# A change to a kernel

A Trainium2 kernel in raw Bass. Each change is traced through the code before it is run; then its result is given, and at the end why.

## The inputs

From the reference program:

~~~python
D_MODEL = 1024
BATCH = 1
SEQ = 512
DEPTH = 2
N_MIXERS = 2
N_MLA = (DEPTH + 1) // 2
N_HGRN = DEPTH // 2
MLA_HEADS = 8
MLA_Q_LORA = 512
MLA_KV_LORA = 256
MLA_NOPE = 128
MLA_ROPE = 64
MLA_V = 128
ROPE_BASE = 10000.0
ATTN_BLOCK = 128
HGRN_HEADS = 8
HGRN_DK = D_MODEL // HGRN_HEADS
HGRN_DV = D_MODEL // HGRN_HEADS
HGRN_CHUNK = 32
D_FF = 4 * D_MODEL
EPS = 1e-6
CHUNK = 64
Q_BLOCK = 128
A_HEADS = 8
A_LAT = 128
IDX_HEADS = 8
IDX_DIM = 64
TOPK_MAX = 256
A_Q_COLS = A_HEADS * A_LAT
A_IN_COLS = A_Q_COLS + A_LAT + IDX_HEADS * IDX_DIM + IDX_DIM + IDX_HEADS
B_HEADS = D_MODEL // 256
B_DK = D_MODEL // B_HEADS
B_DV = 2 * B_DK
B_IN_COLS = 2 * D_MODEL + 2 * (B_HEADS * B_DV)
D_FF_2 = 2816
CONV_W = 3
N_A = (DEPTH + N_MIXERS - 1) // N_MIXERS
N_B = DEPTH // N_MIXERS
_drawn_inputs = setup_inputs
def setup_inputs(seed=0):
    out = dict(first_inputs(seed))
    for name, value in second_inputs(seed + 1).items():
        if name != "x":
            out[name + "_2"] = value
    return out
def setup_inputs(seed=0):
    import zlib
    import numpy as np
    out = dict(_drawn_inputs(seed))
    spreads = {}
    factors = {'hgrn_lb_logits': 7.977,
     'norm_mix_g_2': 3.666,
     'norm_ffn_g_2': 5.184,
     'a_q_g_2': 8.0,
     'a_k_g_2': 8.0,
     'a_iq_g_2': 8.0,
     'a_ik_g_2': 8.0,
     'b_out_g_2': 8.0,
     'f_conv_b_2': 8.0}
    for name, (base, spread) in spreads.items():
        noise = np.random.default_rng([zlib.crc32(name.encode()), seed]).standard_normal(out[name].shape)
        drawn = base * np.exp(spread * noise) if base else spread * noise
        out[name] = __import__('jax').numpy.asarray(drawn.astype(out[name].dtype))
    for name, factor in factors.items():
        out[name] = (out[name] * factor).astype(out[name].dtype)
    return out
~~~

## The kernel

This version passes the check below. Parts that the changes do not touch are left out, as marked.

~~~python
from contextlib import ExitStack
import numpy as np
import concourse.bass as bass
from concourse import mybir
F32 = mybir.dt.float32
F32R = mybir.dt.float32r
I32 = mybir.dt.int32
ALU = mybir.AluOpType
ACT = mybir.ActivationFunctionType
P = 128
T = 512
TB = T // P
D = 1024
DC = D // P
RING = 4
# ... lines 16 to 22 left out
HG_HEADS, HG_CHUNK = 8, 32
HG_N = T // HG_CHUNK
HG_G = P // HG_CHUNK
DSA_HEADS, DSA_LAT, IDX_HEADS, IDX_DIM = 8, 128, 8, 64
# ... lines 27 to 67 left out
class Signal:
    def __init__(self, sem, per=1, credit=0):
        self.sem, self.per, self.credit = sem, per, credit
    def at(self, j, i=0):
        return self.sem, i * self.per + (j + 1 + self.credit)
class Slab:
    def __init__(self, kc, units, parts, across=False):
        self.kc, self.units, self.parts, self.across = kc, units, parts, across
        self.loads = len(parts(0))
class Stage:
    def __init__(self, before, turns, slabs):
        self.turns, self.slabs = turns, slabs
        self.per = sum(s.units for s in slabs)
        assert turns == 1 or (self.per % RING == 0 and len(slabs) % 2 == 0)
        self.base = before.end if before else 0
        self.end = self.base + turns * self.per
        self.slab_base = before.slab_end if before else 0
        self.slab_end = self.slab_base + turns * len(slabs)
        self.loads_base = before.loads_end if before else [0, 0]
        self.loads_per = [0, 0]
        self.first, at = [], 0
        self.loaded_at = []
        for q, s in enumerate(slabs):
            self.first.append(at)
            at += s.units
            self.loads_per[self.slot(q)] += s.loads
            self.loaded_at.append(self.loads_per[self.slot(q)])
        self.loads_end = [b + turns * n for b, n in zip(self.loads_base, self.loads_per)]
        self.before_last = before.slabs[-1].units if before else 0
# ... lines 97 to 112 left out
        last = min(self.before_last, self.slabs[-1].units) if self.turns > 1 else self.before_last
        return i * self.per + self.base - last
def turns(eng, n, body):
# ... lines 116 to 127 left out
def program(nc, x, positions, norm_gains, mla_w_in, mla_q_norm, mla_kv_norm, mla_w_uq, mla_w_ukv, mla_w_o, hgrn_w_in,
# ... lines 129 to 131 left out
    with ExitStack() as ctx:
# ... lines 133 to 136 left out
        def signal(name, per=1, credit=0):
            return Signal(sem(name), per, credit)
# ... lines 139 to 141 left out
        def shared(name, per=1, turns=1):
            s, used = shared_sems.get(name) or (sem(name), 0)
            shared_sems[name] = s, used + per * turns
            return Signal(s, per, used)
        def tile(t, c, width=T):
            return t[:, bass.ds(c * width, width)]
# ... lines 148 to 154 left out
        F = sb("F", 20 * T)
# ... lines 156 to 159 left out
        ident, ones, ones_half = tab["ident"], tab["ones"], tab["ones_half"]
        inv_freq, rope_sign, eps = (tab["small"][:, k:k + 1] for k in range(3))
# ... lines 162 to 170 left out
        iqk_gain = sb("iqk_gain", 1)
# ... lines 172 to 175 left out
        sq = [tile(F, 0), tile(F, 1)]
        log_ms, rstd = tile(F, 2), tile(F, 3)
        tmp = [tile(F, 4), tile(F, 5)]
        psum = [ctx.enter_context(nc.psum_tensor(f"proj{b}", [P, T], F32)) for b in range(RING)]
        aux = [ctx.enter_context(nc.psum_tensor(f"aux{b}", [P, T], F32)) for b in range(4)]
# ... lines 181 to 184 left out
        at = 0
# ... lines 186 to 199 left out
        for name, src in (("dsa_iq", a_iq_g_2), ("dsa_ik", a_ik_g_2)):
# ... lines 201 to 262 left out
        KEYS = (3, 4, 9, 10)
# ... lines 264 to 320 left out
        bank_free = [sem(f"bank_free{b}") for b in range(RING)]
        def raw_view(slot, s):
            if s.across:
                return raw[slot][:, 0:s.kc * T].rearrange("p (k n) -> p k n", k=s.kc)
# ... lines 325 to 327 left out
        FIRST_TABLES = ("small", "ident", "ones")
        FIRST_IN, TABLES_IN = 16 * (1 + len(FIRST_TABLES)), 16 * (len(TABLE_WIDTH) - len(FIRST_TABLES) + 1)
        stored = sem("stored")
        turned = signal("turned")
        x_turned, h_ready = signal("x_turned"), signal("h_ready")
        sq_ready, sq_used = signal("sq_ready"), signal("sq_used")
        log_ready, rstd_ready = signal("log_ready"), signal("rstd_ready")
        setup = signal("setup")
        lb_exp = signal("lb_exp")
        setup_lb_diff = (sem("lb_diff"), 1)
        def log_and_exp(act):
# ... lines 339 to 362 stand in the diff
                if c == 0:
                    pe.wait_ge(log_ready.sem, self.gbase)
# ... lines 365 to 371 stand in the diff
                if n > 0:
                    act.wait_ge(rstd_ready.sem, i * self.gper + n)
                act.wait_ge(sq_used.sem, i * self.per + self.base + (g + 1) * self.chunks)
                act.activation(log_ms, self.bank[:], ACT.Ln, bias=eps, scale=1.0 / self.size).then_inc(log_ready.sem, 1)
                act.wait_ge(log_ready.sem, i * self.gper + n + 1)
                if users is not None:
                    act.wait_ge(*users)
                act.activation(to, log_ms, ACT.Exp, scale=-0.5).then_inc(rstd_ready.sem, 1)
            def ready(self, g=0, i=0):
                return rstd_ready.sem, i * self.gper + self.gbase + g + 1
        class AddedNorm(Norm):
            def __init__(self, chunks, total, tiles=None, load=False):
                super().__init__(chunks)
                self.total, self.running, self.tiles, self.load = total, aux[1][:], tiles or sq, load
            def square(self, act, src, c):
                n = len(self.tiles)
                if c == 0 and self.tiles is sq and self.load:
                    log_and_exp(act)
                if self.base > 0 and c == 0:
                    act.wait_ge(sq_used.sem, self.base)
                if c > n:
                    act.wait_ge(sq_used.sem, self.base + c - n)
                act.activation(self.tiles[c % n] if c else self.running, src, ACT.Square).then_inc(sq_ready.sem, 1)
                if c == self.chunks - 1 and self.tiles is not sq and self.load:
                    log_and_exp(act)
            def add(self, dve, c):
                dve.wait_ge(sq_ready.sem, self.base + c + 1)
                if c >= 2:
                    dve.wait_ge(sq_used.sem, self.base + c - 1)
                dve.tensor_tensor(self.running if c < self.chunks - 1 else self.total, self.running,
                                  self.tiles[c % len(self.tiles)], ALU.add).then_inc(sq_used.sem, 1)
            def sum(self, pe):
                if self.gbase > 0:
                    pe.wait_ge(log_ready.sem, self.gbase)
                pe.wait_ge(sq_used.sem, self.base + self.chunks - 1)
                pe.matmul(self.bank[:], ones[:], self.total, start=True, stop=True).then_inc(sq_used.sem, 1)
        class LastDirect(AddedNorm):
            def add(self, dve, c):
                dve.wait_ge(sq_ready.sem, self.base + c + 1)
                if c >= 2:
                    dve.wait_ge(sq_used.sem, self.base + c - 1)
                dve.tensor_tensor(self.running if c < self.chunks - 2 else self.total, self.running,
                                  self.tiles[c % len(self.tiles)], ALU.add).then_inc(sq_used.sem, 1)
            def sum(self, pe):
                if self.gbase > 0:
                    pe.wait_ge(log_ready.sem, self.gbase)
                pe.wait_ge(sq_used.sem, self.base + self.chunks - 2)
                pe.matmul(self.bank[:], ones[:], self.total, start=True, stop=False).then_inc(sq_used.sem, 1)
                pe.wait_ge(sq_ready.sem, self.base + self.chunks)
                pe.matmul(self.bank[:], ones[:], self.tiles[(self.chunks - 1) % len(self.tiles)], start=False,
                          stop=True).then_inc(sq_used.sem, 1)
        class RoundedSum(Norm):
            def __init__(self, turns, size, total, high, low, one):
                super().__init__(RET_DV // P, turns=turns, size=size)
                self.total, self.running = total, aux[1][:]
                self.high, self.low, self.one = high, low, one
                self.high_ready, self.low_ready = shared("sum_high", 1, turns), shared("sum_low", 1, turns)
            def square(self, act, src, c, i):
                if c == 0:
                    act.wait_ge(sq_used.sem, i * self.per + self.base)
                if c == 3:
                    act.wait_ge(sq_used.sem, i * self.per + self.base + 1)
                act.activation(sq[c % 2] if c else self.running, src, ACT.Square).then_inc(sq_ready.sem, 1)
            def add(self, dve, c, i, final):
                dve.wait_ge(sq_ready.sem, i * self.per + self.base + c + 1)
                if c >= 2:
                    dve.wait_ge(sq_used.sem, i * self.per + self.base + c - 1)
                dve.tensor_tensor(self.total if c == final else self.running, self.running, sq[c % 2],
                                  ALU.add).then_inc(sq_used.sem, 1)
            def round(self, act, i):
                act.wait_ge(sq_used.sem, i * self.per + self.base + 3)
                act.copy(self.high, self.total).then_inc(self.high_ready.sem, 1)
            def rest(self, dve, i):
                dve.wait_ge(*self.high_ready.at(0, i))
                dve.tensor_tensor(self.low, self.total, self.high.bitcast(F32), ALU.subtract).then_inc(self.low_ready.sem, 1)
            def sum(self, pe, i):
                pe.wait_ge(log_ready.sem, i * self.gper + self.gbase)
                pe.wait_ge(*self.low_ready.at(0, i))
                pe.matmul(self.bank[:], self.one, self.high, start=True, stop=False)
                pe.matmul(self.bank[:], self.one, self.low, start=False, stop=True).then_inc(sq_used.sem, 1)
            def sum_at_once(self, pe, i):
                pe.wait_ge(log_ready.sem, i * self.gper + self.gbase)
                pe.wait_ge(sq_used.sem, i * self.per + self.base + 2)
                pe.matmul(self.bank[:], ones[:], self.total, start=True, stop=False).then_inc(sq_used.sem, 1)
                pe.wait_ge(sq_ready.sem, i * self.per + self.base + 4)
                pe.matmul(self.bank[:], ones[:], sq[1], start=False, stop=True).then_inc(sq_used.sem, 1)
        class Split:
            def __init__(self, per, turns=1, tiles=tmp):
                self.whole, self.high, self.low = (shared(f"split_{k}", per, turns) for k in ("whole", "hi", "lo"))
                self.tiles = tiles
# ... lines 462 to 486 left out
        def unit(pe, st, j, kc, hi, lo, i=0, k0=0, ready=None):
            open_unit(pe, st, j, i)
            for k in range(kc):
                if ready:
                    pe.wait_ge(*ready(k))
# ... lines 492 to 508 left out
        def unit_pair(pe, st, j, kc, hi, lo, i, ready):
            for u in (j, j + 1):
                open_unit(pe, st, u, i)
                for k in range(kc - 1):
                    if u == j:
                        pe.wait_ge(*ready(k))
                    unit_chunk(pe, st, u, k, kc, hi, lo)
            pe.wait_ge(*ready(kc - 1))
# ... lines 517 to 525 left out
        class LateNorm:
            def __init__(self, gain_name, gain_at, total, tiles=None, load=False):
                self.norm = AddedNorm(DC, total, tiles, load)
                self.high, self.low = shared("late_hi", DC), shared("late_lo", DC)
                self.gain = (gain_name, gain_at)
            def column(self, c):
                return gain(self.gain[0], self.gain[1] + c)
            def act(self, act, h_at, to=rstd):
                for c in range(DC):
                    act.wait_ge(*h_at(c))
                    act.activation(tile(a_hi, c), tile(hT, c), ACT.Identity, bias=zero,
                                   scale=self.column(c)).then_inc(self.high.sem, 1)
# ... lines 538 to 559 left out
        class PostNorm:
            def __init__(self, gain_at, total, load=False):
                self.norm = LastDirect(DC, total, load=load)
                self.scaled, self.added = shared("post_scaled", DC), shared("post_added", DC)
                self.gain_at = gain_at
                self.rstd, self.scaled_in = aux[0][:], aux[3][:]
            def root(self, act):
                self.norm.root(act, to=self.rstd)
            def dve(self, dve, then=None):
                dve.wait_ge(*self.norm.ready())
# ... lines 570 to 573 left out
                        dve.scalar_tensor_tensor(self.scaled_in, tile(acc, c), gain("norm", self.gain_at + c), self.rstd,
                                                 ALU.mult, ALU.mult).then_inc(self.scaled.sem, 1)
# ... lines 576 to 579 left out
        class Attention:
            def __init__(self, heads, turns, scale, pr, pt, following, row_scale=None, chained=False):
                self.heads, self.scale, self.pr, self.pt, self.row_scale = heads, scale, pr, pt, row_scale
                self.following, self.chained = following, chained
                self.n = n = heads * TB
                s = lambda k: shared(f"attn_{k}", n, turns)
                self.scores, self.masked, self.exped, self.inverted, self.normed, self.turned, self.turned_out = (
                    s(k) for k in ("scores", "masked", "exped", "inverted", "normed", "turned", "turned_out"))
                self.biased = s("biased") if row_scale else self.masked
                self.out = shared("attn_out", heads, turns)
                self.out_hi = shared("attn_out_hi", heads, turns)
                self.out_lo = shared("attn_out_lo", heads, turns)
# ... lines 592 to 621 left out
            def dve(self, dve, i, bias, out_lo, out_hi):
                for s in range(self.n + 6):
                    if s < self.n:
                        w, r = self.keys(s), slice(s % RING, s % RING + 1)
                        dve.wait_ge(*self.scores.at(s, i))
                        plain_wait(dve, s % RING)
# ... lines 628 to 646 left out
            def act(self, act, i, out_hi):
                for s in range(self.n + 5):
# ... lines 649 to 653 left out
                    if s < self.n:
                        w, r = self.keys(s), slice(s % RING, s % RING + 1)
                        act.wait_ge(*self.biased.at(s, i))
                        act.activation(self.pr[s % RING][:, 0:w], self.pr[s % RING][:, 0:w], ACT.Exp,
                                       bias=(row_bias if self.row_scale else row_min)[:, r],
                                       scale=self.row_scale(s)[1] if self.row_scale else -1.0,
# ... lines 660 to 670 left out
        pre_mla = LateNorm("norm", 0, tile(F, 12), sq + [tmp[0]] + [tile(F, 8 + k) for k in range(4)], load=True)
# ... lines 672 to 690 left out
        class Mlp:
            def __init__(self, l):
                self.l, self.st = l, st_mlp[l]
                self.pre = LateNorm("norm", 32 * l + 16, tile(F, 8), [tile(F, 10 + k) for k in range(DC - 1)])
                self.split = Split(DC, self.st.turns)
                self.factor, self.factor_ready = tile(F, 6), shared("mlp_factor_ready")
                self.post = PostNorm(32 * l + 24, tile(F, 9))
                self.relu = [aux[2][:], aux[3][:]]
                self.square = [aux[0][:], aux[1][:]]
            def pe(self, pe):
                def block(i, first):
# ... lines 702 to 707 left out
                    for m in range(DC):
                        unit(pe, self.st, DC + m, DC, g_hi, g_lo, i,
                             ready=(lambda k: self.split.low.at(k, i)) if m == 0 else None)
# ... lines 711 to 714 left out
            def act(self, act, h_at):
                self.pre.act(act, h_at)
                act.activation(self.factor, log_ms, ACT.Exp, scale=-1.0).then_inc(self.factor_ready.sem, 1)
                def block(i):
                    for j in range(DC):
                        emptied(act, self.st, j, i)
                        self.split.free(act, j, i)
                        act.activation(self.square[j % 2], self.relu[j % 2],
                                       ACT.Square).then_inc(self.split.whole.sem, 1)
                        act.wait_ge(*self.split.whole.at(j, i))
                        act.copy(tile(g_hi, j), self.square[j % 2]).then_inc(self.split.high.sem, 1)
# ... lines 726 to 761 left out
        class OutProj:
            def __init__(self, st, hi, lo, post):
                self.st, self.hi, self.lo, self.post = st, hi, lo, post
# ... lines 765 to 769 left out
            def pe(self, pe, ready, begun=0):
                if begun:
                    pe.wait_ge(*ready(DC - 1))
# ... lines 773 to 791 left out
        pre_hg = LateNorm("norm", 32, tile(F, 7), [tile(F, 10 + k) for k in range(DC - 1)])
# ... lines 793 to 797 left out
        hg_qdec = tile(F, 19)
        hg_qrel, hg_krel, hg_dec, hg_kdec = hg_e
        hg_state, hg_v, hg_kT, hg_a, hg_gate = tile(acc, 0, 4 * T), tile(acc, 4), tile(acc, 5), tile(acc, 6), tile(acc, 7)
        hg_f_ready, hg_k_ready, hg_logf_ready, hg_b_ready, hg_d_ready, hg_d2_ready = (
            signal(f"hg_{n}_ready") for n in ("f", "k", "logf", "b", "d", "d2"))
        hg_e_ready = signal("hg_e_ready", 4)
        hg_q_ready, hg_sig_ready, hg_gate_ready = (signal(f"hg_{n}_ready") for n in ("q", "sig", "gate"))
        hg_rel_ready, hg_dec_ready = signal("hg_rel_ready", 2), signal("hg_dec_ready", 2)
        hg_cleared = signal("hg_cleared")
        hg_scores, hg_masked = signal("hg_scores"), signal("hg_masked")
        hg_v_turned, hg_v_ready, hg_k_turned, hg_kT_ready = (
            signal(f"hg_{n}") for n in ("v_turned", "v_ready", "k_turned", "kT_ready"))
        hg_u, hg_state_ready = signal("hg_u"), signal("hg_state_ready", HG_N - 1)
        hg_o = signal("hg_o")
        hg_squares, hg_log, hg_rstd = r_square, r_log, r_col
        hg_ytok = tmp[1]
        hg_summed, hg_logged, hg_rooted, hg_scaled, hg_y_turned = (
            signal(f"hg_{n}") for n in ("summed", "logged", "rooted", "scaled", "y_turned"))
        first_halves, half_high = signal("first_halves"), signal("half_high")
        s_hg = Split(1, HG_HEADS)
        post_hg = PostNorm(40, tile(F, 7))
        out_hg = OutProj(st_hg_o, g_hi, g_lo, post_hg)
        mlp.append(Mlp(1))
        pre_dsa = LateNorm("mix", 0, tile(F, 14), [tile(F, 6 + k) for k in range(DC - 1)])
        dsa_factor = tile(F, 15)
        idx_q, idx_k = [tile(F, 6 + c) for c in range(4)], tile(F, 10)
        dsa_cT, dsa_kT, dsa_c = tile(F, 11), tile(F, 12), tile(F, 13)
        dsa_bias = [None, tmp[0], tile(F, 16), tile(F, 17)]
        idx_rel = [tile(F, 18), tile(F, 19), tile(acc, 6), tile(acc, 7)]
# ... lines 827 to 834 stand in the diff
        c_turned, c_ready = signal("c_turned"), signal("c_ready")
        wi_ready, wi_scaled = signal("wi_ready"), signal("wi_scaled")
        r_sums, r_ready, r_factors = (signal(n) for n in ("r_sums", "r_ready", "r_factors"))
        rel_ready, rel_taken, rel_scaled, rel_first, rel_added = (
            signal(n) for n in ("rel_ready", "rel_taken", "rel_scaled", "rel_first", "rel_added"))
        dsa_bias_ready = signal("dsa_bias_ready")
        DSA_TURN = 4
        DSA_COLS = DSA_TURN * TB
        n_dq = Norm(DSA_TURN, groups=DSA_HEADS // DSA_TURN, size=DSA_LAT, bank=aux[2])
        q_ln_ready, q_rough_ready = (signal(f"q_{n}_ready", DSA_HEADS // DSA_TURN) for n in ("ln", "rough"))
        q_step = signal("q_step", 5)
        at_dsa = [Attention(DSA_TURN, 1, DSA_SCALE, [tile(F, k) for k in (10, 11, 18, 19)], sq, [st_dsa_o.bank(0)],
# ... lines 847 to 849 left out
        REL = [(b, h) for b in range(1, TB) for h in range(IDX_HEADS)]
        Q0 = 6
        REL_SPLIT = {9: 2, 11: 3}
        class Ffn:
            def __init__(self, l):
                self.l = l
                self.pre = LateNorm("ffn", DC * l, tile(F, 14), load=l == 1)
                self.u = [[tile(F, 6 + 2 * s + r) for r in range(2)] for s in range(2)]
                self.x = [[aux[2 * s + r][:] for r in range(2)] for s in range(2)]
                self.parts = []
                for k, (st, first, size) in enumerate(st_ffn[l]):
                    self.parts.append((st, first, size, Split(size, st.turns), shared("ffn_tap2", 2 * size, st.turns),
                                       shared("ffn_tap1", 2 * size, st.turns), shared("ffn_tap0", 2 * size, st.turns),
                                       shared("ffn_silu", size, st.turns)))
                self.last = st_ffn[l][-1]
            def h_at(self, c):
                st, _, size = self.last
# ... lines 867 to 881 left out
            def act(self, act, h_at):
                self.pre.act(act, h_at)
                l = self.l
                for st, first, size, split, tap2, tap1, tap0, silu in self.parts:
                    def block(i):
                        for j in range(size):
                            for s in range(2):
# ... lines 889 to 891 left out
                                act.activation(u, self.x[s][j % 2], ACT.Identity, bias=conv_col(l, 3, c),
                                               scale=conv_col(l, 2, c)).then_inc(tap2.sem, 1)
# ... lines 894 to 899 left out
            def dve(self, dve, then=None):
                dve.wait_ge(*self.pre.norm.ready())
                l = self.l
                for st, first, size, split, tap2, tap1, tap0, silu in self.parts:
                    def block(i):
# ... lines 905 to 908 left out
                        for j in range(size):
                            for s in range(2):
                                u, x, n = self.u[s][j % 2], self.x[s][j % 2], 2 * j + s
                                bank = arrived(dve, st, n, i)
                                dve.tensor_tensor(x, bank[:], rstd, ALU.mult).then_inc(*taken(st, n))
                                if s == 0 and j >= 1:
                                    rest(j - 1)
                                for k in (1, 0):
                                    back = 2 - k
                                    dve.wait_ge(*(tap2 if k else tap1).at(n, i))
                                    dve.scalar_tensor_tensor(
                                        u[:, back:T], x[:, 0:T - back], conv_col(l, k, i * DC + first + j + s * FF2C),
                                        u[:, back:T], ALU.mult, ALU.add).then_inc((tap1 if k else tap0).sem, 1)
# ... lines 922 to 926 left out
                        for m in range(DC):
                            bank = arrived(dve, st, 2 * size + m, i)
                            dve.tensor_tensor(tile(hT, m), bank[:], tile(hT, m),
                                              ALU.add).then_inc(*taken(st, 2 * size + m))
# ... lines 931 to 963 left out
        def _(sp):
# ... lines 965 to 967 left out
            def row_parts():
                for dst, src in row_loads:
                    sp.dma_start(dst, src).then_inc(rows_in, 16)
# ... lines 971 to 976 left out
            for st in stages:
                def load(i):
                    for q, s in enumerate(st.slabs):
# ... lines 980 to 986 left out
                        for c, n, src in s.parts(i):
                            sp.dma_start(v[:, :, c:c + n], src).then_inc(loaded[st.slot(q)], 16)
# ... lines 989 to 994 left out
        def _(pool):
            pool.wait_ge(first_in, FIRST_IN)
            def rel_sums(b):
                w = (b + 1) * P
                for h in range(IDX_HEADS):
                    r = (b - 1) * IDX_HEADS + h
                    pool.wait_ge(*rel_scaled.at(r - IDX_HEADS))
                    if h:
                        pool.wait_ge(*rel_added.at(r - IDX_HEADS - 1))
# ... lines 1004 to 1006 left out
            def key_scaled():
                pool.wait_ge(*key_gained.at(0))
                pool.wait_ge(*n_key.ready())
                pool.tensor_tensor(dsa_kT, dsa_kT, rstd, ALU.mult).then_inc(key_ready.sem, 1)
# ... lines 1011 to 1030 left out
            for st in stages:
                def split(i):
                    for q, s in enumerate(st.slabs):
                        pool.wait_ge(loaded[st.slot(q)], st.loaded(q, i))
                        v = raw_view(st.slot(q), s)
                        for m in range(s.units):
# ... lines 1037 to 1041 left out
                            elif st.base + j >= RING:
                                pool.wait_ge(unit_done, st.done(j - RING, i))
                            pool.tensor_tensor(pool_carrier[:], zero, zero, ALU.add)
                            kc = DC if s.across else s.kc
                            if s.across:
                                src = raw[st.slot(q)][:, m * DC * P:(m + 1) * DC * P].rearrange("p (k n) -> p k n", k=DC)
                            else:
                                src = v[:, :, m * P:m * P + P]
# ... lines 1050 to 1054 left out
                            if halves_apart:
# ... lines 1056 to 1058 left out
                                pool.wait_ge(unit_done, st.done(j - RING, i))
                            pool.tensor_scalar(hi[:, n:], src[:, n:], 1.0, 0.0, ALU.mult, ALU.add).then_inc(hi_split, 1)
# ... lines 1061 to 1075 left out
        def _(act):
# ... lines 1077 to 1080 left out
            def sine(k, dst, src):
                act.wait_ge(*angle_ready.at(k))
                act.activation(dst, src, ACT.Sin).then_inc(sin_ready.sem, 1)
# ... lines 1084 to 1095 left out
            act.activation(lb[:, DC:3 * DC], lb[:, DC:3 * DC], ACT.Exp).then_inc(lb_exp.sem, 1)
# ... lines 1097 to 1128 left out
            def hg_gates(i):
# ... lines 1130 to 1132 left out
                act.activation(hg_logf, hg_f, ACT.Ln).then_inc(hg_logf_ready.sem, 1)
                log_and_exp(act)
                act.wait_ge(*hg_d_ready.at(0, i))
                act.activation(hg_e[0], hg_d, ACT.Exp).then_inc(hg_e_ready.sem, 1)
                act.activation(hg_e[1], hg_d, ACT.Exp, scale=-1.0).then_inc(hg_e_ready.sem, 1)
                act.activation(hg_e[2], hg_b, ACT.Exp).then_inc(hg_e_ready.sem, 1)
                act.wait_ge(*hg_d2_ready.at(0, i))
                act.activation(hg_e[3], hg_d2, ACT.Exp).then_inc(hg_e_ready.sem, 1)
# ... lines 1141 to 1145 left out
            def hg_normed(i):
# ... lines 1147 to 1152 left out
                act.activation(hg_log[:], hg_squares[:], ACT.Ln, bias=eps, scale=1.0 / P).then_inc(hg_logged.sem, 1)
                act.wait_ge(*hg_logged.at(0, i))
                act.activation(hg_rstd[:], hg_log[:], ACT.Exp, scale=-0.5).then_inc(hg_rooted.sem, 1)
# ... lines 1156 to 1177 left out
            pre_dsa.act(act, mlp[1].post.added.at, dsa_factor)
            by_head = lambda t, h0, h1: t.rearrange("p (b h) -> p b h", b=TB)[:, :, h0:h1]
            def iq_root(n, h0, h1):
                act.wait_ge(sq_used.sem, n.base + n.chunks)
                act.activation(by_head(iq_log[:], h0, h1), by_head(iq_cols, h0, h1), ACT.Ln, bias=eps,
                               scale=1.0 / IDX_DIM).then_inc(log_ready.sem, 1)
                act.wait_ge(log_ready.sem, n.gbase + 1)
                act.activation(by_head(iq_rstd[:], h0, h1), by_head(iq_log[:], h0, h1), ACT.Exp,
                               scale=-0.5).then_inc(rstd_ready.sem, 1)
            def rel_relu(r):
                w = (REL[r][0] + 1) * P
                if r >= IDX_HEADS + 4:
                    act.wait_ge(*rel_added.at(r - IDX_HEADS - 4))
                elif r >= 4:
                    act.wait_ge(*rel_first.at(r - 4))
                act.wait_ge(*rel_ready.at(r))
                act.activation(idx_rel[r % 4][:, 0:w], aux[r % 2][:, 0:w], ACT.Relu).then_inc(rel_taken.sem, 1)
            def rel_scale(r):
                b, h = REL[r]
                w, c = (b + 1) * P, b * IDX_HEADS + h
                if r == IDX_HEADS:
                    act.wait_ge(*wi_scaled.at(0))
                act.wait_ge(*rel_taken.at(r))
                act.activation(idx_rel[r % 4][:, 0:w], idx_rel[r % 4][:, 0:w], ACT.Identity, bias=zero,
                               scale=wi_tok[:, c:c + 1]).then_inc(rel_scaled.sem, 1)
            for g in range(3):
                emptied(act, st_dsa, IQ_UNIT[g])
                n_iq.square(act, idx_q[g], g)
                if g == 1:
# ... lines 1207 to 1220 stand in the diff
            act.activation(r_col[:], r_log[:], ACT.Exp, scale=-0.5).then_inc(r_ready.sem, 1)
            act.wait_ge(*r_ready.at(2))
            act.activation(r_square[:], r_square[:], ACT.Identity, bias=zero, scale=1.0 / DSA_LAT).then_inc(r_factors.sem, 1)
            act.activation(r_col[:], r_col[:], ACT.Identity, bias=zero, scale=0.5).then_inc(r_factors.sem, 1)
            emptied(act, st_dsa, C_UNIT)
            n_key.square(act, dsa_cT, 0)
            act.activation(dsa_kT, dsa_cT, ACT.Identity, bias=zero, scale=qk_gain[:]).then_inc(key_gained.sem, 1)
            act_block = lambda t, g, b: t[:, g * DSA_COLS:(g + 1) * DSA_COLS].rearrange("p (c b) -> p c b", b=TB)[:, :, b:b + 1]
            def q_root(g):
                s = slice(g * DSA_COLS, (g + 1) * DSA_COLS)
                act.wait_ge(sq_used.sem, n_dq.base + (g + 1) * DSA_TURN)
                act.wait_ge(*r_factors.at(0))
                for b in range(TB):
                    last = act.activation(act_block(q_ms[:], g, b), act_block(aux[2], g, b), ACT.Identity, bias=eps,
                                          scale=r_square[:, b:b + 1])
                last.then_inc(log_ready.sem, 1)
                act.wait_ge(log_ready.sem, n_dq.gbase + g + 1)
                act.activation(q_log[:, s], q_ms[:, s], ACT.Ln).then_inc(q_ln_ready.sem, 1)
                act.wait_ge(*q_ln_ready.at(g))
                act.activation(q_rough[:, s], q_log[:, s], ACT.Exp, scale=-0.5).then_inc(q_rough_ready.sem, 1)
            def q_take(q):
                bank = arrived(act, st_dsa, Q0 + q)
                n_dq.square(act, bank[:], q % DSA_TURN, q // DSA_TURN)
                if q == 6:
                    act.wait_ge(*rel_added.at(len(REL) - IDX_HEADS - 1))
                act.copy(tile(acc, q), bank[:]).then_inc(*taken(st_dsa, Q0 + q))
            for h in range(IDX_HEADS):
                rel_relu(IDX_HEADS + h)
                rel_scale(IDX_HEADS + h)
# ... lines 1250 to 1271 left out
            def ret_head(st, i, h, last):
                early = 2 if last else RV
                for b in range(ret_wide):
                    act.wait_ge(*ret_v_done.at(b, h))
                    act.activation(ret_v_hi[b], psum[st.bank(b)][:], ACT.Identity, bias=zero,
                                   scale=ret_cols[:, b:b + 1]).then_inc(ret_v_high.sem, 1)
# ... lines 1278 to 1306 left out
        def _(dve):
# ... lines 1308 to 1337 left out
            dve.wait_ge(*pre_mla.norm.ready())
# ... lines 1339 to 1364 left out
            def normed_c(n, gain_name, first, count_c):
                dve.wait_ge(*n.ready())
# ... lines 1367 to 1409 left out
            dve.wait_ge(*pre_hg.norm.ready())
# ... lines 1411 to 1480 left out
            mlp[1].dve(dve, pre_dsa)
            pre_dsa.adds(dve)
            dve.wait_ge(*pre_dsa.norm.ready())
            def dsa_take(g, dst):
                bank = arrived(dve, st_dsa, g)
                dve.tensor_tensor(dst, bank[:], dsa_factor, ALU.mult).then_inc(*taken(st_dsa, g))
            for g in range(3):
                dsa_take(IQ_UNIT[g], idx_q[g])
            bank = arrived(dve, st_dsa, IK_UNIT)
            for r in range(2):
                there = slice(r * IDX_DIM, (r + 1) * IDX_DIM)
# ... lines 1492 to 1500 stand in the diff
            dve.wait_ge(*wi_scaled.at(0))
            for h in range(IDX_HEADS):
                dve.wait_ge(*rel_taken.at(h))
                if h:
                    dve.wait_ge(*rel_first.at(h - 1))
                c = IDX_HEADS + h
                dve.scalar_tensor_tensor(dsa_bias[1][:, 0:2 * P], idx_rel[h % 4][:, 0:2 * P], wi_tok[:, c:c + 1],
                                         dsa_bias[1][:, 0:2 * P] if h else causal("admissible", 1), ALU.mult,
                                         ALU.add).then_inc(rel_first.sem, 1)
                if h == 5:
                    dsa_take(C_UNIT, dsa_cT)
            for b in range(1, TB):
                w = (b + 1) * P
                score = dsa_bias[b][:, 0:w]
                dve.wait_ge(*(rel_added.at((b - 1) * IDX_HEADS - 1) if b > 1 else rel_first.at(IDX_HEADS - 1)))
# ... lines 1516 to 1523 left out
            for g in range(DSA_HEADS // DSA_TURN):
                dve.wait_ge(*n_dq.ready(g))
# ... lines 1526 to 1535 left out
            dve.wait_ge(*pre_ret.norm.ready())
            for table in (ret_cos, ret_sin):
                dve.tensor_tensor(table[:], table[:], rstd, ALU.mult).then_inc(ret_factors.sem, 1)
            dve.tensor_copy(ret_factor[:], rstd).then_inc(ret_factors.sem, 1)
# ... lines 1540 to 1557 left out
            def ret_head(st, i, h, last):
# ... lines 1559 to 1600 left out
                dve.wait_ge(*n_ret.ready(0, h))
# ... lines 1602 to 1650 left out
            for k in range(2 * TB):
                dve.wait_ge(*out_turned.at(k))
                dve.tensor_copy(acc[:, k * T:k * T + T], aux[k % 4][:]).then_inc(out_ready.sem, 1)
        @block.tensor
        def _(pe):
# ... lines 1656 to 1681 left out
            def mla_heads(st, i):
# ... lines 1683 to 1693 left out
                for j in range(st.per):
# ... lines 1695 to 1702 left out
                    else:
                        unit(pe, st, j, MLA_KV // P, g_hi, g_lo, k0=MLA_Q // P,
                             ready=(lambda k: s_c.low.at(4 + k)) if j == KEYS[0] else None)
# ... lines 1706 to 1749 left out
            def hg_output(i):
# ... lines 1751 to 1754 left out
                for n in range(1, HG_N):
                    g, c = n // HG_G, n % HG_G
                    there = slice(c * HG_CHUNK, (c + 1) * HG_CHUNK)
# ... lines 1758 to 1808 left out
            hg_outer(HG_HEADS - 1)
            unit_chunk(pe, st_hg_o, 1, HG_HEADS - 2, DC, g_hi, g_lo)
            out_hg.early(pe, (2,))
            hg_output(HG_HEADS - 1)
            open_unit(pe, st_hg_o, 3, 0)
            for k in range(DC - 1):
                if k == DC - 3:
                    hg_turn(HG_HEADS - 1)
                unit_chunk(pe, st_hg_o, 3, k, DC, g_hi, g_lo)
            out_hg.pe(pe, hg_ready, 4)
# ... lines 1819 to 1826 stand in the diff
                    pe.wait_ge(log_ready.sem, n_dq.gbase + 1)
                n_dq.sum_tokens(pe, c, lambda b: c * TB + b, ones[:, 0:1])
            def rel_pair(r):
                b, h = REL[r]
                w = (b + 1) * P
                if r >= 2:
                    pe.wait_ge(*rel_taken.at(r - 1))
                for k in range(2):
                    rows = slice(k * IDX_DIM, (k + 1) * IDX_DIM)
                    pe.matmul(aux[k][:, 0:w], idx_q[h // 2][rows, b * P:b * P + P], idx_k[rows, 0:w],
# ... lines 1837 to 1843 stand in the diff
                        pe.transpose(wi_cols[:, b * IDX_HEADS:(b + 1) * IDX_HEADS],
# ... lines 1845 to 1863 stand in the diff
                unit_chunk(pe, st_dsa, Q0, k, DC, a_hi, a_lo)
                if k % 2:
                    rel_pair(IDX_HEADS + k - 1)
                if k == 4:
                    emptied(pe, st_dsa, C_UNIT)
                    turn_block(pe, aux[2], dsa_cT).then_inc(c_turned.sem, 1)
            open_unit(pe, st_dsa, Q0 + 1, 0)
            for k in range(DC):
                if k == 2:
                    pe.wait_ge(*c_ready.at(0))
                    n_key.sum(pe, 0)
                unit_chunk(pe, st_dsa, Q0 + 1, k, DC, a_hi, a_lo)
            q_sums(0)
            for q in (2, 3):
                open_unit(pe, st_dsa, Q0 + q, 0)
                for k in range(DC):
                    unit_chunk(pe, st_dsa, Q0 + q, k, DC, a_hi, a_lo)
                    if k % 4 == 3:
                        rel_pair(2 * IDX_HEADS + (q - 2) * (DC // 2) + k // 2 - 1)
# ... lines 1883 to 1888 left out
            def dsa_score(g, t, o, w):
                if g == 0 and t == 2:
                    for q in range(DSA_HEADS - RING, DSA_HEADS):
# ... lines 1892 to 1905 left out
            for j in (2, 3):
                unit(pe, st_ret_qk, j, DC, a_hi, a_lo)
                if j == 2:
                    pe.wait_ge(*pre_ret.norm.ready())
# ... lines 1910 to 1971 left out
            def ret_out(st, j, i, h, paired=False):
                if paired:
                    unit_pair(pe, st, j, RV, g_hi, g_lo, i, lambda k: s_ret.low.at(k, h))
                for m in range(2 if paired else 0, DC):
                    unit(pe, st, j + m, RV, g_hi, g_lo, i,
                         ready=(lambda k: s_ret.low.at(k, h)) if m == 0 else None)
# ... lines 1978 to 2020 left out
~~~

## The check

Each version is built for the chip and then run in the instruction-level simulator with its race detector on. The run must end, and the outputs must be finite and agree with the reference within bounds. A version can fail by a data race, a semaphore race, a deadlock, NaN or inf, wrong values, a read of memory that it has not written, or a refusal by the build. The simulator fills memory that was never written with NaN and refuses most reads of bytes that still belong to an earlier tile.

## Change 1, to the kernel above

~~~diff
--- before.py
+++ after.py
@@ -339,24 +339,25 @@
             act.preload_act_table_set("natural_log_exp_and_others")
         class Norm:
             squares = groups_done = 0
-            def __init__(self, chunks, turns=1, groups=1, matrix=ones, size=None, bank=aux[0]):
+            def __init__(self, chunks, turns=1, groups=1, matrix=ones, size=None, bank=aux[0], squares=None):
+                self.squared = squares or sq
                 self.chunks, self.per, self.gper = chunks, chunks * groups, groups
                 self.matrix, self.bank, self.size = matrix, bank, size or chunks * P
                 self.base, self.gbase = Norm.squares, Norm.groups_done
                 Norm.squares += turns * self.per
                 Norm.groups_done += turns * groups
             def square(self, act, src, c, g=0, i=0):
-                m, n = self.base + g * self.chunks + c, len(sq)
+                m, n = self.base + g * self.chunks + c, len(self.squared)
                 before = m - n + 1 if c >= n else m - c
                 if before > 0:
                     act.wait_ge(sq_used.sem, i * self.per + before)
-                act.activation(sq[c % n], src, ACT.Square).then_inc(sq_ready.sem, 1)
+                act.activation(self.squared[c % n], src, ACT.Square).then_inc(sq_ready.sem, 1)
             def sum(self, pe, c, g=0, i=0):
                 m = self.base + g * self.chunks + c
                 if c == 0 and self.gbase + g > 0:
                     pe.wait_ge(log_ready.sem, i * self.gper + self.gbase + g)
                 pe.wait_ge(sq_ready.sem, i * self.per + m + 1)
-                pe.matmul(self.bank[:], self.matrix[:], sq[c % len(sq)], start=c == 0,
+                pe.matmul(self.bank[:], self.matrix[:], self.squared[c % len(self.squared)], start=c == 0,
                           stop=c == self.chunks - 1).then_inc(sq_used.sem, 1)
             def sum_tokens(self, pe, c, column, groups):
                 m, n = self.base + c, groups.shape[1]
@@ -365,7 +366,7 @@
                 pe.wait_ge(sq_ready.sem, m + 1)
                 for t in range(0, T, 32):
                     k, there = column(t // P), slice(t % P, t % P + 32)
-                    last = pe.matmul(self.bank[there, k:k + n], sq[c % 2][:, t:t + 32], groups, start=True, stop=True)
+                    last = pe.matmul(self.bank[there, k:k + n], self.squared[c % len(self.squared)][:, t:t + 32], groups, start=True, stop=True)
                 last.then_inc(sq_used.sem, 1)
             def root(self, act, g=0, i=0, users=None, to=rstd):
                 n = self.gbase + g
@@ -827,8 +828,9 @@
         wiT = tile(F, 16)
         IQ_UNIT, IK_UNIT, C_UNIT = (0, 1, 2, 4), 3, 5
         r_cols, wi_cols, iq_cols = (aux[3][:, k:k + n] for k, n in ((0, TB), (32, TB * IDX_HEADS), (64, TB * IDX_HEADS)))
-        n_iq = Norm(3, size=IDX_DIM, bank=aux[3])
-        n_ik = Norm(1, matrix=ones_half, size=IDX_DIM)
+        n_iq = Norm(3, size=IDX_DIM, bank=aux[3], squares=sq + [tile(F, 17)])
+        ik_square, ik_log = tile(F, 14), log_ms
+        ik_squared, ik_summed, ik_logged, ik_ready = (signal(f"ik_{n}") for n in ("squared", "summed", "logged", "ready"))
         n_iq_last = Norm(1, size=IDX_DIM, bank=aux[3])
         n_key = Norm(1, bank=aux[2])
         idx_ready, key_gained, key_ready = signal("idx_ready"), signal("key_gained"), signal("key_ready")
@@ -1207,14 +1209,19 @@
                     act.wait_ge(*r_sums.at(0))
                     act.activation(r_log[:], r_cols, ACT.Ln, bias=eps, scale=1.0 / D).then_inc(r_ready.sem, 1)
             emptied(act, st_dsa, IK_UNIT)
-            n_ik.square(act, idx_k, 0)
+            act.activation(ik_square, idx_k, ACT.Square).then_inc(ik_squared.sem, 1)
+            act.wait_ge(*ik_summed.at(0))
+            act.activation(ik_log, aux[0][:], ACT.Ln, bias=eps, scale=1.0 / IDX_DIM).then_inc(ik_logged.sem, 1)
+            act.wait_ge(*ik_logged.at(0))
+            act.activation(rstd, ik_log, ACT.Exp, scale=-0.5).then_inc(ik_ready.sem, 1)
             iq_root(n_iq, 0, 6)
             act.copy(wi_tok[:], wi_cols).then_inc(wi_ready.sem, 1)
-            n_ik.root(act)
+            for r in range(RING):
+                rel_relu(r)
             emptied(act, st_dsa, IQ_UNIT[3])
             n_iq_last.square(act, idx_q[3], 0)
             iq_root(n_iq_last, 6, 8)
-            for r in range(IDX_HEADS):
+            for r in range(RING, IDX_HEADS):
                 rel_relu(r)
             act.wait_ge(*r_ready.at(0))
             act.activation(r_square[:], r_log[:], ACT.Exp, scale=-1.0).then_inc(r_ready.sem, 1)
@@ -1492,9 +1499,9 @@
                 dve.tensor_tensor(idx_k[there, :], bank[0:IDX_DIM, :], dsa_factor[there, :], ALU.mult)
             dve.scalar_tensor_tensor(wiT[0:IDX_HEADS, :], bank[IDX_DIM:IDX_KW, :], IDX_SCALE, dsa_factor[0:IDX_HEADS, :],
                                      ALU.mult, ALU.mult).then_inc(*taken(st_dsa, IK_UNIT))
+            dve.wait_ge(*ik_ready.at(0))
+            dve.scalar_tensor_tensor(idx_k, idx_k, iqk_gain[:], rstd, ALU.mult, ALU.mult).then_inc(idx_ready.sem, 1)
             dsa_take(IQ_UNIT[3], idx_q[3])
-            dve.wait_ge(*n_ik.ready())
-            dve.scalar_tensor_tensor(idx_k, idx_k, iqk_gain[:], rstd, ALU.mult, ALU.mult).then_inc(idx_ready.sem, 1)
             dve.wait_ge(*wi_ready.at(0))
             dve.wait_ge(*n_iq_last.ready())
             dve.tensor_tensor(wi_tok[:], wi_tok[:], iq_rstd[:], ALU.mult).then_inc(wi_scaled.sem, 1)
@@ -1819,8 +1826,9 @@
             mlp[1].pe(pe)
             units_together(pe, st_dsa, range(3), pre_dsa, 0)
             pre_dsa.sum_in_unit(pe, st_dsa, IK_UNIT, a_hi, a_lo)
-            for b in range(TB):
-                last = pe.matmul(r_cols[:, b:b + 1], pre_dsa.norm.total[:, b * P:b * P + P], ones[:, 0:1], start=True, stop=True)
+            for t in range(0, T, 32):
+                there = slice(t % P, t % P + 32)
+                last = pe.matmul(r_cols[there, t // P:t // P + 1], pre_dsa.norm.total[:, t:t + 32], ones[:, 0:1], start=True, stop=True)
             last.then_inc(r_sums.sem, 1)
             def q_sums(c):
                 if c == DSA_TURN:
@@ -1837,7 +1845,10 @@
                               start=True, stop=True).then_inc(rel_ready.sem, 1)
             open_unit(pe, st_dsa, IQ_UNIT[3], 0)
             for k in range(DC):
-                if k == 2:
+                if k == 4:
+                    pe.wait_ge(*ik_squared.at(0))
+                    pe.matmul(aux[0][:], ones_half[:], ik_square, start=True, stop=True).then_inc(ik_summed.sem, 1)
+                if k == 5:
                     pe.wait_ge(*r_ready.at(0))
                     emptied(pe, st_dsa, IK_UNIT)
                     for b in range(TB):
@@ -1845,19 +1856,21 @@
                                      wiT[0:IDX_HEADS, b * P:b * P + P], ident[0:IDX_HEADS, 0:IDX_HEADS])
                     for c in range(3):
                         n_iq.sum_tokens(pe, c, lambda b, c=c: 64 + b * IDX_HEADS + 2 * c, halves)
-                if k == 5:
-                    n_ik.sum(pe, 0)
                 unit_chunk(pe, st_dsa, IQ_UNIT[3], k, DC, a_hi, a_lo)
             open_unit(pe, st_dsa, C_UNIT, 0)
             for k in range(DC):
+                if k == 0:
+                    pe.wait_ge(*idx_ready.at(0))
+                    rel_pair(0)
+                if k == 2:
+                    rel_pair(2)
                 unit_chunk(pe, st_dsa, C_UNIT, k, DC, a_hi, a_lo)
                 if k == 2:
                     emptied(pe, st_dsa, IQ_UNIT[3])
                     pe.wait_ge(*wi_ready.at(0))
                     n_iq_last.sum_tokens(pe, 0, lambda b: 64 + b * IDX_HEADS + 6, halves)
-                    pe.wait_ge(*idx_ready.at(0))
-                if k >= 3 and k % 2:
-                    rel_pair(k - 3)
+                if k == 5:
+                    rel_pair(4)
             rel_pair(6)
             open_unit(pe, st_dsa, Q0, 0)
             for k in range(DC):
~~~

### Trace

1. Hunks in order.
- `Norm` gains `squares=None`, kept as `self.squared`. `square`, `sum` and `sum_tokens` index that list.
- `n_iq` gets three tiles: F0, F1, F17. `n_ik` goes, replaced by `ik_square` (F14), `ik_log` (`log_ms`, F2) and four signals.
- ACT: n_ik's square and root become an explicit Square, Ln and Exp. `rel_relu(0..3)` moves ahead of `n_iq_last`.
- DVE: the `idx_k` scaling moves ahead of `dsa_take(IQ_UNIT[3], ...)`.
- PE: `r_cols` is built from 16 matmuls of 32 tokens instead of 4 of 128.
- PE: the ik sum sits at k==4 of unit 4, the transposes and `n_iq` sums at k==5. `rel_pair(0)`, `(2)`, `(4)` sit at k=0, 2, 5 of `C_UNIT`.

2. Constructor. `AddedNorm` calls `super().__init__(chunks)` and `RoundedSum` passes keywords, so both get `sq`. For `n_dq`, `c % len(self.squared)` is `c % 2` as before; with turns of 4, `square` indexes q%4 and `sum_tokens` c up to 7, and parity agrees (q=4 gives c=0, and 4%2=0). Nothing moves for the other norms.

3. `n_iq` with n=3. For c=0,1,2, m=base+c, and c<n, so `before = m - c = base`. ACT waits only for earlier norms' uses, writing F0, F1 and F17, one tile each. PE reads `self.squared[c % 3]` after `sq_ready >= base+c+1`. No slot is reused within the group. `n_iq_last` has c=0 and waits `sq_used >= base`, which includes the three PE uses, so F0 is free.

4. Does F17 hold something live? It is `dsa_bias[3]`. Its consumers, the b=3 sums, start at r=16 and wait `rel_scaled.at(8)`. ACT's `rel_scale` at r=8 waits `wi_scaled`, which DVE issues after `n_iq_last.ready()`, itself after `n_iq`'s sums. `pre_dsa` uses F6 to F12 and F14; Mlp(1) uses F6, F8 to F16. Earlier HGRN uses precede the MLP and its norm. F17 is clear.

5. F14 is `pre_dsa.norm.total`. Can ACT's Square overwrite it while PE still reads it? The readers are the norm's sum and the `r_cols` matmuls, the last of which increments `r_sums`. ACT does `act.wait_ge(*r_sums.at(0))` inside the g loop, before the new Square. TensorE matmuls complete in program order by the Trainium skill's TensorE page, so the last increment covers all 16.

6. `r_cols` by 32 tokens: t=0 goes to rows 0:32 of column 0, t=96 to rows 96:128 of column 0, t=128 to rows 0:32 of column 1, t=480 to rows 96:128 of column 3. All 128×4 elements are written. Each output starts at a 32-multiple, with a 128×32 stationary and a 128×1 moving operand, the shapes `sum_tokens` has. `start=True` clears only written bits in the bank and quadrant, not data, as the skill's PSUM page says, and no accumulation is open in aux[3].

7. The ik chain. ACT waits `emptied(act, st_dsa, IK_UNIT)`, which follows DVE's wiT instruction and both idx_k halves; Square writes F14 and raises `ik_squared` to 1. PE at k==4 waits 1, writes aux[0], raises `ik_summed`. ACT Ln reads aux[0], raises `ik_logged`, waits it, then Exp writes `rstd`. DVE waits `ik_ready` and rewrites idx_k in place. The Square's read of idx_k precedes that write through this chain.

8. Removed waits: n_ik.root waited `rstd_ready`, and n_ik.sum waited `log_ready`. Are F2, F3 and aux[0] still protected? pre_dsa's Ln and Exp finish before DVE's `pre_dsa.norm.ready()` wait, hence before the IK take, before `emptied`, before the Square. DVE's earlier reads of `rstd` and of aux[0] (post norm) precede that take on the same queue. Both waits are implied.

9. Counts. `Norm.squares` and `groups_done` each drop one from `n_iq_last` on. Increments drop equally: the ik operations touch their own signals. `iq_root(n_iq)` waits base+3 and gbase+1; `n_iq_last` then waits the next values. Each remaining increment has one norm, in sequence. The four new signals are each single-producer with target 1.

10. aux[3]: PE's transposes at k==5 wait `r_ready.at(0)`, after ACT read `r_cols`. `iq_root(n_iq)` waits for the third sum, hence also the transposes; the `wi_cols` copy follows. PE's next write, `n_iq_last.sum_tokens`, waits `wi_ready`. No bank conflict.

11. Deadlock by hand. PE k==4 of unit 4 needs `ik_squared`; ACT reaches it needing only units 0 to 3, r_sums, and older sq_used. ACT then blocks on `ik_summed`, which PE gives. PE k==5 needs values already raised. ACT's `iq_root(n_iq)` and copy proceed. PE at C k==0 waits `idx_ready`; DVE needs only `ik_ready` now, not unit 4. rel_ready goes to 2, ACT relus 0 and 1. At k==2 `rel_pair(2)` waits `rel_taken.at(1)`, met; rel_ready 4, ACT relus 2 and 3.

12. Next, the same k==2: `emptied(IQ_UNIT[3])` comes from DVE, `wi_ready` is done, and sq_ready comes from `n_iq_last.square`, which follows relu 3, already fed. At k==5 `rel_pair(4)` waits `rel_taken.at(3)`, met. ACT relu 4 waits `rel_first.at(0)`: DVE has `wi_scaled` after `n_iq_last.ready`, fed by PE's sum at k==2. `rel_pair(6)` waits `rel_taken.at(5)`; relu 5 waits `rel_first.at(1)`, available. DVE's `C_UNIT` take at h==5 follows the finished unit 5. No cycle.

13. `idx_ready` now precedes idx_q[3]. Which pair reads idx_q[3]? `rel_pair(6)`, h//2=3; PE passed `emptied(pe, st_dsa, IQ_UNIT[3])` at k==2, after that take. Pairs 0, 2, 4 read idx_q[0..2], written by DVE before idx_k. The first write to aux[0] by `rel_pair(0)` follows `idx_ready`, after ACT's Ln read. Pairs reuse aux[0] and aux[1] only after `rel_taken.at(r-1)`.

14. Early relus write F18, F19, acc 6 and acc 7. The post norm's reads of acc finished on DVE before `pre_dsa.adds`, ahead of `idx_ready`. The later `rstd` writer, n_key.root, comes after `emptied(IQ_UNIT[3])` on ACT, which follows DVE's read of `rstd` for idx_k.

15. Four more semaphores against the skill's 256 per core: the total lies partly in omitted lines and cannot be formed; no printed line shows exhaustion.

16. Weighing: the riskiest new access is the Square into F14 over `pre_dsa`'s total, closed by the `r_sums` wait; next is idx_q[3] after the earlier `idx_ready`, closed by `emptied`. No fault found; a pass is forecast, with the semaphore total the main residue.

Verdict before the run: it passes the check (chance of passing: 85 in 100).

### Result

The version passed the check. It also gave the right result on a Trainium2 chip.

## Why change 1 passed

A near version deadlocked:

~~~text
DeadlockException: Deadlock detected!
simulate(): machine quiescent with 39 timeline(s) still parked — deadlock:
  core 0 I-12768: parked on SemWait { wait: SyncWait { sync_type: semaphore, id: 180, ant_name: Some("ik_squared"), wait_mode: sem_ge_imm, wait_value: Some(1), wait_reg: None }, receive_overhead_ns: 29 }
  core 0 I-1598: parked on SemWait { wait: SyncWait { sync_type: semaphore, id: 104, ant_name: Some("unit_done"), wait_mode: sem_ge_imm, wait_value: Some(210), wait_reg: None }, receive_overhead_ns: 35 }
[cut]
~~~

From that version to this one (the hunks that bear on the fault; one other is left out):

~~~diff
--- before.py
+++ after.py
@@ -340,5 +340,6 @@
         class Norm:
             squares = groups_done = 0
-            def __init__(self, chunks, turns=1, groups=1, matrix=ones, size=None, bank=aux[0]):
+            def __init__(self, chunks, turns=1, groups=1, matrix=ones, size=None, bank=aux[0], squares=None):
+                self.squared = squares or sq
                 self.chunks, self.per, self.gper = chunks, chunks * groups, groups
                 self.matrix, self.bank, self.size = matrix, bank, size or chunks * P
@@ -347,9 +348,9 @@
                 Norm.groups_done += turns * groups
             def square(self, act, src, c, g=0, i=0):
-                m, n = self.base + g * self.chunks + c, len(sq)
+                m, n = self.base + g * self.chunks + c, len(self.squared)
                 before = m - n + 1 if c >= n else m - c
                 if before > 0:
                     act.wait_ge(sq_used.sem, i * self.per + before)
-                act.activation(sq[c % n], src, ACT.Square).then_inc(sq_ready.sem, 1)
+                act.activation(self.squared[c % n], src, ACT.Square).then_inc(sq_ready.sem, 1)
             def sum(self, pe, c, g=0, i=0):
                 m = self.base + g * self.chunks + c
@@ -366,5 +367,5 @@
                 for t in range(0, T, 32):
                     k, there = column(t // P), slice(t % P, t % P + 32)
-                    last = pe.matmul(self.bank[there, k:k + n], sq[c % 2][:, t:t + 32], groups, start=True, stop=True)
+                    last = pe.matmul(self.bank[there, k:k + n], self.squared[c % len(self.squared)][:, t:t + 32], groups, start=True, stop=True)
                 last.then_inc(sq_used.sem, 1)
             def root(self, act, g=0, i=0, users=None, to=rstd):
@@ -828,5 +829,5 @@
         IQ_UNIT, IK_UNIT, C_UNIT = (0, 1, 2, 4), 3, 5
         r_cols, wi_cols, iq_cols = (aux[3][:, k:k + n] for k, n in ((0, TB), (32, TB * IDX_HEADS), (64, TB * IDX_HEADS)))
-        n_iq = Norm(3, size=IDX_DIM, bank=aux[3])
+        n_iq = Norm(3, size=IDX_DIM, bank=aux[3], squares=sq + [tile(F, 17)])
         ik_square, ik_log = tile(F, 14), log_ms
         ik_squared, ik_summed, ik_logged, ik_ready = (signal(f"ik_{n}") for n in ("squared", "summed", "logged", "ready"))
~~~

The easiest break is a cycle between ACT and PE around `ik_squared`. On PE, `pe.wait_ge(*ik_squared.at(0))` at `k == 4` now precedes the `n_iq.sum_tokens` calls at `k == 5`. On ACT, all three `n_iq.square` calls precede the Square that raises `ik_squared`. So none of those three squares may depend on an `n_iq` sum.

`squares=sq + [tile(F, 17)]` ensures this. With n=3, c=2 takes `before = m - c`, which is base: only uses by earlier norms. The code decides this.

The near version has the two-tile `sq`. There c=2 gives `m - n + 1` = base+1, so ACT waits for the first `n_iq` sum. PE cannot reach that sum before `ik_squared`, which ACT raises only after that square. The message agrees: I-12768 is parked on `ik_squared` at 1. ACT's own wait on `sq_used` is not in the printed part of the message, so that half is read from the code. The `unit_done` 210 wait is likely downstream.

The kernel before the change also had two tiles. It was safe because the `n_iq` sums stood at `k == 2`, ahead of `n_ik.sum` at `k == 5`, so PE freed a tile before waiting for the ik square.

The trace in hindsight. Step 3 decided it: with n=3 and c=2, `before = m - c = base`, so no square waits for an `n_iq` sum. Step 11 used this when it said ACT reaches the ik Square needing "older sq_used" only. It did not say that two tiles would need base+1 and close the cycle, which is what the near run shows.

The result settles for this version the doubt of step 15: the build accepted the semaphores. Step 4's "Earlier HGRN uses precede" and step 14's post norm reads rested partly on left-out lines; the simulator reported no race there. The right result on the chip is a separate fact.

To carry over. When a wait on a new signal is placed ahead of sums that free square tiles, compute for each square that precedes the signal's producer the `sq_used` value it waits for, and check that PE can reach it without passing the new wait.
